# A change to a kernel

A Trainium2 kernel in Tile. Each change is traced through the code before it is run; then its result is given, and at the end why.

## The inputs

From the reference program:

~~~python
D_MODEL = 1024
BATCH = 1
SEQ = 512
DEPTH = 1
CTX_LEN = 256
GRID_W = 64
N_HEADS = 16
N_KV_HEADS = 4
GROUP = N_HEADS // N_KV_HEADS
HEAD_DIM = D_MODEL // N_HEADS
ATTN_WIDTH = N_HEADS * HEAD_DIM
KV_WIDTH = N_KV_HEADS * HEAD_DIM
WINDOW = 128
Q_BLOCK = 128
ROPE_BASE = 10000.0
CONV_WIDTH = D_MODEL
CONV_SIZE = 3
N_EXPERTS = 16
EXPERT_FF = D_MODEL
CAPACITY_FACTOR = 2
N_MOD = 6
IN_WIDTH = ATTN_WIDTH + 2 * KV_WIDTH + 3 * CONV_WIDTH + 2 * D_MODEL
EPS = 1e-6
NEG_INF = -1e30
CHUNK = 64
EXPAND = 2
E_A = EXPAND * D_MODEL // 2
E_B = EXPAND * D_MODEL // 2
A_GROUPS = 8
A_BLOCK = 128
B_GROUPS = 8
CONV_WIDTH_2 = 31
PLE_DIM = 256
NORM_EPS = 1e-6
LN_EPS = 1e-5
N_IN = 3 * E_A + 3 * E_B + 2 * D_MODEL
SPLIT_IDX = [E_A, 2 * E_A, 3 * E_A, 3 * E_A + E_B, 3 * E_A + 2 * E_B,
             3 * E_A + 3 * E_B, 3 * E_A + 3 * E_B + D_MODEL]
_drawn_inputs = setup_inputs
def setup_inputs(seed=0):
    out = dict(first_inputs(seed))
    for name, value in second_inputs(seed + 1).items():
        if name != "x":
            out[name + "_2"] = value
    return out
def setup_inputs(seed=0):
    import zlib
    import numpy as np
    out = dict(_drawn_inputs(seed))
    spreads = {}
    factors = {'ctx': 4.488,
     'b_mod': 2.902,
     'norm1_g': 6.328,
     'attn_sink': 8.0,
     'norm2_g': 28.949,
     'final_norm_g': 2.942,
     'b_in_2': 5.691,
     'a_ln_g_2': 22.746,
     'a_ln_b_2': 56.334,
     'a_bs_2': 8.874,
     'b_conv_b_2': 8.0,
     'b_gn_g_2': 16.178,
     'b_gn_b_2': 43.548,
     'ple_norm_g_2': 38.319,
     'c_ctx': 2.89}
    for name, (base, spread) in spreads.items():
        noise = np.random.default_rng([zlib.crc32(name.encode()), seed]).standard_normal(out[name].shape)
        drawn = base * np.exp(spread * noise) if base else spread * noise
        out[name] = jnp.asarray(drawn.astype(out[name].dtype))
    for name, factor in factors.items():
        out[name] = (out[name] * factor).astype(out[name].dtype)
    return out
~~~

## The kernel

This version passes the check below. Parts that the changes do not touch are left out, as marked.

~~~python
from contextlib import ExitStack
import numpy as np
import concourse.bass as bass
import concourse.tile as tile
from concourse import mybir
from concourse._compat import with_exitstack
F32 = mybir.dt.float32
F32R = mybir.dt.float32r
BF16 = mybir.dt.bfloat16
AF = mybir.ActivationFunctionType
OP = mybir.AluOpType
PSUM = bass.MemoryType.PSUM
T, D, L, HD, NE, CAP = 512, 1024, 256, 64, 16, 64
KT = D // 128
NT = T // 128
# ... lines 16 to 50 left out
def tile_two_blocks(ctx: ExitStack, tc: tile.TileContext, a, out):
    nc = tc.nc
    ACT, DVE, PE, POOL, SP = nc.scalar, nc.vector, nc.tensor, nc.gpsimd, nc.sync
    ctx.enter_context(tc.manual_schedule())
    cp = ctx.enter_context(tc.tile_pool(name="cp", bufs=1))
# ... lines 56 to 58 left out
    def big(name, shape, dt=F32):
        return bp.tile([128] + shape, dt, name=name, tag="B")
    def flat(name):
        v = a[name]
        if len(v.shape) > 1:
            names = " ".join(f"d{i}" for i in range(len(v.shape)))
            v = v.rearrange(f"{names} -> ({names})")
        return v
    def rows(name):
        v = flat(name)
        return v.rearrange("(r p) -> r p", p=128), v.shape[0] // 128
# ... lines 70 to 77 left out
    def bank(name="pb", shape=(512,), dt=F32):
        return cur["ps"].tile([128] + list(shape), dt, name=name, tag="b")
# ... lines 80 to 90 left out
    xb = [big(f"x{i}", [2, D]) for i in range(2)]
    cb = big("ctx", [2, D])
    SP.dma_start(out=xb[0], in_=x_d[:, 0:2])
    for i, n in enumerate(("c", "c_ctx")):
        SP.dma_start(out=vc[8 * i:8 * i + 8], in_=rows(n)[0])
    SP.dma_start(out=xb[1], in_=x_d[:, 2:4])
# ... lines 97 to 100 left out
    vt_ = big("vrows", [4, 128])
    vt = [vt_[:, i] for i in range(4)]
    loads = []
    for gi, g in enumerate(groups):
        r = 0
        for n in g:
            v, k = rows(n)
            loads.append((vt[gi][r:r + k], v))
            col[n] = (gi, r)
            r += k
        used.append(r)
# ... lines 112 to 118 left out
    def mod_load(n):
        w = ep.tile([128, KT, 256], F32, name="wm", tag="wm")
        SP.dma_start(out=w, in_=w_mod[:, n * 256:n * 256 + 256].rearrange("(k p) n -> p k n", p=128))
# ... lines 122 to 132 left out
    def brows(tag, name, off=0, n=D, q=None):
# ... lines 134 to 141 left out
    def power(dst):
        POOL.tensor_tensor(dst, dst, mhalf.to_broadcast(list(dst.shape)), op=OP.pow)
# ... lines 144 to 149 left out
        p_ = bank()
# ... lines 151 to 154 left out
    class Weights:
# ... lines 156 to 159 left out
        def load(self, upto):
            while self.nd <= min(upto, len(self.specs) - 1):
                w, c0 = self.specs[self.nd][:2]
                k = w.shape[0] // 128
                n = 2048 // k
                raw = wp.tile([128, k, n], F32, name="wr", tag="wr")
                SP.dma_start(out=raw, in_=w[:, c0:c0 + n].rearrange("(k p) n -> p k n", p=128))
                self.raw[self.nd] = raw
                self.nd += 1
        def begin(self):
# ... lines 170 to 178 left out
            sh = list(raw.shape[1:])
            if kind in self.allocs:
                hi, lo = self.allocs[kind](sh)
            else:
                hi = wp.tile([128] + sh, F32R, name="wh", tag="wh")
                lo = wp.tile([128] + sh, F32R, name="wl", tag="wl")
# ... lines 185 to 187 left out
        def steps(self, i, n=4, lo_engine=None):
# ... lines 189 to 191 left out
            def step(j, second):
# ... lines 193 to 195 left out
                k = raw.shape[1] // n
# ... lines 197 to 214 left out
    class Split:
        def __init__(self, name, n, alloc=None, k=KT):
            alloc = alloc or big
# ... lines 218 to 229 left out
        PE.matmul(ps, ah, bh, start=first, stop=False)
        PE.matmul(ps, ah, bl, start=False, stop=False)
        PE.matmul(ps, al, bh, start=False, stop=last)
    def gemm_ct(ps, w, m, xs, nk=KT):
        wh, wl = w
        ms = slice(m * 128, m * 128 + 128)
        for k in range(nk):
            mm3(ps, wh[:, k, ms], wl[:, k, ms], xs.hi(k), xs.lo(k), k == 0, k == nk - 1)
            yield
    def gemm_tc(ps, w, t, xs, nk=KT):
        wh, wl = w
        ts = slice(t * 128, t * 128 + 128)
        for k in range(nk):
            mm3(ps, xs.hi(k, ts), xs.lo(k, ts), wh[:, k], wl[:, k], k == 0, k == nk - 1)
            if k % 2:
                yield
    def run(gen):
        for _ in gen:
            pass
    RATE = 1.8
    class Filler:
        def __init__(self):
            self.q, self.late, self.acc = [], [], 0.0
        def add(self, gen):
            self.q.append(gen)
        def defer(self, steps, fn):
            self.late.append([steps, fn])
# ... lines 257 to 263 left out
        def fill(self, n):
            while n > 0 and self.q:
                try:
                    next(self.q[0])
# ... lines 268 to 281 left out
        def run(self, gen):
            for _ in gen:
                self.tick()
    F = Filler()
    p_ = bank()
# ... lines 287 to 293 left out
        p_ = bank()
# ... lines 295 to 297 left out
        p_ = bank("pb", (256,))
# ... lines 299 to 306 left out
        p_ = bank("pb", (256,))
# ... lines 308 to 314 left out
    xt = [big(f"xt{i}", [4, 512]) for i in range(2)]
# ... lines 316 to 318 left out
    def unit(t0, between=lambda: None):
# ... lines 320 to 322 left out
        rstd(rs[:, t0:t0 + 2], ss[:, t0:t0 + 2], D, 1e-6)
# ... lines 324 to 332 left out
    for g in range(4):
        if g < 3:
            specs.append((w_in, 256 * (g + 1)))
        for c in (1536, 3584, 2560):
            specs.append((w_in, c + 256 * g))
            if len(mods) > 8:
                specs.append(mods.pop(0))
    for j in range(4):
        for p_ in ((w_in, 4608 + 256 * j), (w_pa1, 256 * j), (w_in, 5632 + 256 * j), (w_pc1, 256 * j)):
            specs.append(p_)
            if j in (1, 2):
                specs.append(mods.pop(0))
# ... lines 345 to 354 left out
    SP.dma_start(out=cb, in_=a["ctx"][0].rearrange("(t p) d -> p t d", p=128))
# ... lines 356 to 361 left out
        p_ = bank()
# ... lines 363 to 369 left out
        p_ = bank("pb", (2, 256))
# ... lines 371 to 384 left out
    def modulated(dst, t_, k, i):
        sc, sh = ga1[:, k, i:i + 1], modc[:, k, i:i + 1]
        l = full[:, nfull[0] % 2, 0:t_.shape[-1]]
# ... lines 388 to 393 left out
        for p_ in banks:
# ... lines 395 to 428 left out
    SP.dma_start(out=cst2, in_=a["consts"][:, nc0:CL["cmask"].start])
    sink = cp.tile([128, 16], F32, name="sink")
    SP.dma_start(out=sink, in_=brow("attn_sink", 0, 16))
    wr_ = cp.tile([128, KT, 16], F32, name="wr_")
    SP.dma_start(out=wr_.rearrange("p (q k) e -> p q (k e)", k=2), in_=a["w_router"][0].rearrange("(q p k) e -> p q (k e)", p=128, k=2))
# ... lines 434 to 489 left out
    sp = pa.enter_context(tc.tile_pool(name="spA", bufs=2, reuse_waits="tile"))
# ... lines 491 to 507 left out
    def k_post(part):
        pk = kacc[part].rearrange("p (t c) -> p t c", t=2)
        kst = big("kst", [2, 4, 2, 2, 64], F32R)
        kr = pk.rearrange("p t (h d) -> p t h d", d=64) if part == 2 else rope(pk, 2 * part)
# ... lines 512 to 516 left out
    def k_T(part, kst):
        for g in range(4):
            p_ = bank("pT", (2, 2, 128), F32R)
# ... lines 520 to 539 left out
    oT = [big(f"oT{i}", [4, 512]) for i in range(2)]
    yT = [big(f"yT{i}", [4, 512]) for i in range(2)]
# ... lines 542 to 547 left out
    def q_group(g):
        i, w = nextw()
        nxt = W.steps(i + 1)
        qT = big("qT", [4, 512], F32R)
        qTs[g] = qT
        def q_T(tp, qst):
            for hp in range(2):
                p_ = bank("pT", (2, 2, 128), F32R)
# ... lines 556 to 562 left out
        for tp in range(2):
            pq = bank("pq", (2, 256))
            for j in range(2):
                for s, _ in enumerate(gemm_tc(pq[:, j], w, 2 * tp + j, hx)):
                    ahead(nxt, 8 * tp + 4 * j + s)
                    yield
# ... lines 569 to 573 left out
    def ct_chunk(xs, post, hooks=None):
# ... lines 575 to 577 left out
        for m in range(2):
            p_ = bank()
            for s, _ in enumerate(gemm_ct(p_, w, m, xs)):
# ... lines 581 to 583 left out
                yield
# ... lines 585 to 617 left out
    def mod_hooks(h, dst, add, after):
        w = []
        def step(k):
            if not w:
                w.append(nextw()[1])
# ... lines 623 to 636 left out
        p_ = bank("pb", (4,))
# ... lines 638 to 641 left out
    def conv_posts(j):
        zt = []
        def post_u(m, p_):
            if not m:
                zt.append(sp.tile([128, 2, 514], F32, name="zs", tag="zs", bufs=1))
# ... lines 647 to 663 left out
    class Block:
# ... lines 665 to 677 left out
        def scores(self, i):
# ... lines 679 to 691 left out
            self.P.append(p_)
# ... lines 693 to 706 left out
        def values(self):
# ... lines 708 to 710 left out
            for kk in range(nk + 1):
                last = pt
                if kk < nk:
                    p_ = bank("pT", (4, 128))
# ... lines 715 to 718 left out
                yield
# ... lines 720 to 726 left out
    def order():
        n = 0
        for g in range(4):
            if g < 3:
                yield q_group(g + 1)
            for post in conv_posts(g):
# ... lines 733 to 737 left out
                yield ct_chunk(hx, post, hooks)
# ... lines 739 to 743 left out
    F.run(q_group(0))
# ... lines 745 to 748 left out
    for n, new in enumerate(blocks):
# ... lines 750 to 753 left out
        for i in range(5):
# ... lines 755 to 759 left out
            next(vals, None)
# ... lines 761 to 774 left out
    def big2(name, shape, dt=F32):
        return bp2.tile([128] + shape, dt, name=name, tag="B2")
    def tmp(name="t", shape=(512,), dt=F32):
        return tp.tile([128] + list(shape), dt, name=name, tag="t")
    one = gp.tile([128, 128], F32, name="one")
    DVE.memset(one, 1.0)
    def gate_start(tag, off):
        g_ = gp.tile([128, D], F32, name=tag, tag=tag)
        DVE.memset(g_, 0.0)
        ACT.dma_start(out=g_[0:1], in_=bass.AP(tensor=a["b_mod"].tensor, offset=a["b_mod"].offset + off,
                                               ap=[[0, 1], [1, D]]))
        return g_
    def gate_row(dst):
        p_ = bank()
        PE.matmul(p_, one, dst, start=True, stop=True)
        ACT.activation(dst, p_, AF.Copy)
    os_ = Split("os", 512, big2)
    ys_ = Split("ys", 512)
    mg_ = []
    def bigm(name, shape, dt):
        mg_.append(0)
        return (big2 if len(mg_) in (1, 3) else big)(name, shape, dt)
# ... lines 797 to 800 left out
    elist = [(wmats[w][e][256 * q:256 * q + 256], 2, D) for p in range(8) for w in range(3)[:2 if p == 7 else 3]
             for q in range(4) for e in (2 * p, 2 * p + 1)]
    lasts = [[(0, 4), (4, 4)], [(0, 2), (2, 2), (4, 2), (6, 2)]]
    elist += [(wmats[2][e][128 * k:128 * (k + nk), 512 * n:512 * n + 512], nk, 512) for n in range(2)
              for k, nk in lasts[n] for e in (14, 15)]
    epools = {"B": bp, "B2": bp2, "wr": wp, "wh": wp, "wl": wp}
    etiles = []
    def eload(tags):
        for tag in tags.split():
            i = len(etiles)
            if i < len(elist) and not (tag == "wr" and i >= len(elist) - 14):
                w, k, nc_ = elist[i]
                if tag == "X":
                    t_ = [gp.tile([128, D], F32, name="ewa", tag="g1b"),
                          cp.tile([128, CL["cmask"].start - nc0], F32, name="ewb", tag="cst2")[:, 0:D]]
                    for j in range(2):
                        SP.dma_start(out=t_[j], in_=w.rearrange("(p k) n -> p k n", k=2)[:, j])
                    etiles.append((t_, tag))
                    continue
                t_ = epools[tag].tile([128, 2048], F32, name="ew", tag=tag)
                t_ = t_[:, 0:k * nc_].rearrange("p (k n) -> p k n", k=k)
                for j in range(0, k, 2):
                    SP.dma_start(out=t_[:, j:j + 2], in_=w[128 * j:128 * j + 256].rearrange("(p k) n -> p k n", k=2))
                etiles.append(([t_[:, j] for j in range(k)], tag))
    g1b, g2b = gate_start("g1b", 2048), gate_start("g2b", 5120)
    for j in range(4):
# ... lines 827 to 837 left out
        for q, (xs, post) in enumerate(((hx, gate), (os_, proj_a), (hx, gate), (ys_, proj_c))):
# ... lines 839 to 843 left out
            if j == 1 and q == 0:
                eload("B2 B")
# ... lines 846 to 848 left out
            run(ct_chunk(xs, post, hooks))
    xr = [big(f"xr{i}", [2, D]) for i in range(2)]
    W.load(len(specs) - 2)
    for i in range(2):
        SP.dma_start(out=xr[i], in_=x_d[:, 2 * i:2 * i + 2])
    def xrow(t, s=slice(None)):
        return xr[t // 2][:, t % 2, s]
    def half(n):
        return slice(n * 512, n * 512 + 512)
# ... lines 858 to 864 left out
    def router_prep():
        p_ = bank("pb", (16,))
        for k in range(KT):
            PE.matmul(p_, sh2[:, k:k + 1].to_broadcast([128, 128]), wr_[:, k], start=(k == 0), stop=(k == KT - 1))
        DVE.tensor_copy(rb, p_)
        DVE.tensor_mul(wr_, wr_, ga2[:, :, None].to_broadcast([128, KT, 16]))
    aff = gp.tile([128, NT, 32], F32, name="aff")
    DVE.memset(aff, 0.0)
    DVE.tensor_copy(aff[:, :, 16], C("tok"))
    x1_d = dp.tile([T, D], F32, name="x1_d")
    s1 = cp.tile([128, 4], F32, name="s1")
    sq1 = cp.tile([128, NT, 2], F32, name="sq1")
    lg = gp.tile([128, NT, 16], F32, name="lg")
    ra = tp.tile([128, 512], F32, name="ra", tag="t")
    rb_ = tp.tile([128, 512], F32, name="rb_", tag="t")
    l01, l012, l3 = rb_[:16, 0:64], rb_[:16, 192:257], rb_[:16, 257:322]
    DVE.memset(rb_[:16, 192:193], 3.0)
    DVE.memset(rb_[:16, 257:258], 3.0)
    pp = ra[:, 384:512].rearrange("p (t c) -> p t c", t=NT)
    tri_ = cp.tile([128, 512], BF16, name="tri_", tag="sT")
    tri, ones = tri_[:, 0:128], tri_[:, 128:256]
    ge = tri_[:, 256:384].rearrange("p (t c) -> p t c", t=NT)
    DVE.tensor_scalar(tri, C("mask")[:, 256:384], 0.0, None, op0=OP.is_equal)
    DVE.memset(ones, 1.0)
    def top64(src, work, dst):
        at = [src]
        def step(r):
            m8 = dst[:, 8 * r:8 * r + 8]
            DVE.max(out=m8, in_=at[0])
            if r < 7:
                DVE.match_replace(out=work, in_to_replace=m8, in_values=at[0], imm_value=-1.0)
                at[0] = work
        return [lambda r=r: step(r) for r in range(8)]
    def small(name, n):
        return cp.tile([128, n], F32, name=name, tag=name, bufs=2)
    def post_x1(t, s_, pv):
        DVE.tensor_mul(pv, pv, g1b[:, s_])
        DVE.tensor_add(xrow(t, s_), pv, xrow(t, s_))
    xTs = {}
    def half_T(t, n):
        p_ = bank("pT", (4, 128))
        for i in range(4):
            PE.transpose(p_[:, i], xrow(t, dcol(4 * n + i)), ident)
        xTs[t] = tmp("xT", (4, 128))
        if n and t == NT - 1:
            DVE.tensor_copy(xTs[t], p_)
        else:
            ACT.activation(xTs[t], p_, AF.Copy)
        ACT.activation(bank("jk"), xrow(t, half(n)), AF.Square, accum_out=sq1[:, t, n:n + 1])
        if n:
            DVE.tensor_add(s1[:, t:t + 1], sq1[:, t, 0:1], sq1[:, t, 1:2])
            rstd(s1[:, t:t + 1], s1[:, t:t + 1], D, 1e-6)
            DVE.tensor_copy(aff[:, t, 17:18], s1[:, t:t + 1])
            ACT.dma_start(out=x1_d[t * 128:t * 128 + 128], in_=xrow(t))
    def half_mm(t, n):
        pl = bank("pl", (16,))
        for i in range(4):
            PE.matmul(pl, xTs[t][:, i], wr_[:, 4 * n + i], start=(i == 0), stop=(i == 3))
        l = lg[:, t]
        if not n:
            DVE.tensor_copy(l, pl)
            return
        DVE.tensor_add(l, l, pl)
        DVE.scalar_tensor_tensor(l, l, s1[:, t:t + 1], rb, op0=OP.mult, op1=OP.add)
        mx = small("mx", 2)
        DVE.tensor_reduce(mx[:, 0:1], l, axis=mybir.AxisListType.X, op=OP.max)
        DVE.tensor_scalar(mx[:, 0:1], mx[:, 0:1], -1.0, None, op0=OP.mult)
        ACT.activation(l, l, AF.Exp, bias=mx[:, 0:1], accum_out=mx[:, 1:2])
        DVE.reciprocal(mx[:, 1:2], mx[:, 1:2])
        DVE.tensor_scalar(aff[:, t, :16], l, mx[:, 1:2], None, op0=OP.mult)
    def router_aff(t):
        pt = bank("pt", (128,))
        PE.transpose(pt[:16, :], aff[:, t, 0:16], ident)
        dst = (ra[:16, 0:128], ra[:16, 128:256], rb_[:16, 64:192], ra[:16, 256:384])[t]
        DVE.tensor_copy(dst, pt[:16, :])
    rank01 = top64(ra[:16, 0:256], ra[:16, 0:256], l01)
    rank012 = top64(rb_[:16, 0:192], rb_[:16, 0:192], l012[:, 1:65])
    rank3 = top64(ra[:16, 256:384], ra[:16, 256:384], l3[:, 1:65])
    def ranks(l, n):
        for f in l[:n]:
            f()
# ... lines 946 to 998 stand in the diff
    pc = ExitStack()
    psC = pc.enter_context(tc.tile_pool(name="psC", bufs=2, space=PSUM, reuse_waits="tile"))
    cur["ps"] = psC
    def bank3(name):
        return psC.tile([128, 2, 512], F32, name=name, tag="s2", bufs=3)
    ranks(rank012, 8)
    ranks(rank3, 8)
# ... lines 1006 to 1021 stand in the diff
        PE.matmul(cnt[:, t + 1:], ones, ge[:, t, None, :].to_broadcast([128, NT - 1 - t, 32]), start=False, stop=False)
    for t in range(NT):
        PE.matmul(cnt[:, :, 16:32], ones, ge[:, t, None, 0:16].to_broadcast([128, NT, 16]), start=False,
                  stop=(t == NT - 1))
# ... lines 1026 to 1034 stand in the diff
        DVE.tensor_tensor(Gu[p].rearrange("p t (e s) -> p t e s", e=2),
                          C("iota")[:, None, None, :].to_broadcast([128, NT, 2, 64]),
                          post[:, :, 2 * p:2 * p + 2, None].to_broadcast([128, NT, 2, 64]), op=OP.is_equal)
    onehot(0)
    Gs = tmp("Gs", (NT, 128))
    DVE.tensor_mul(Gs, Gu[0], s1[:, :, None].to_broadcast([128, NT, 128]))
    onehot(1)
    def gather(k0, n):
        p_ = bank("pg", (n, 128))
        for d in range(n):
            for t in range(NT):
                PE.matmul(p_[:, d], xrow(t, dcol(k0 + d)), Gs[:, t], start=(t == 0), stop=(t == NT - 1))
        for d in range(n):
            k = k0 + d
            ACT.activation(xe[:, 0, k], p_[:, d], AF.Identity, bias=sh2[:, k:k + 1], scale=ga2[:, k:k + 1])
    gt_ = cp.tile([128, 8], F32, name="gt_")
    sl = cp.tile([128, 8], F32, name="sl")
    ix = cp.tile([128, 8], mybir.dt.uint32, name="ix")
    def gates(p):
        p_ = bank("pg", (18,))
        for t in range(NT):
            PE.matmul(p_, Gu[p][:, t], aff[:, t, 0:18], start=(t == 0), stop=(t == NT - 1))
        if p:
            DVE.tensor_copy(ix[:, p:p + 1], p_[:, 16:17])
            DVE.tensor_copy(sl[:, p:p + 1], p_[:, 17:18])
        for e in range(2):
            es = slice(64 * e, 64 * e + 64)
            DVE.tensor_copy(gt_[es, p:p + 1], p_[es, 2 * p + e:2 * p + e + 1])
        if p:
            r = xe[:, p % 2].rearrange("p k c -> p (k c)")
            POOL.indirect_dma_start(out=r, out_offset=None, in_=x1_d,
                                    in_offset=bass.IndirectOffsetOnAxis(ap=ix[:, p:p + 1], axis=0))
            ACT.activation(r, r, AF.Copy, scale=sl[:, p:p + 1])
    def slots(p, n):
        r = xe[:, p % 2].rearrange("p k c -> p (k c)")
        p_ = bank("pg", (4, 128))
        for i in range(4):
            PE.transpose(p_[:, i], r[:, dcol(4 * n + i)], ident)
        for i in range(4):
            k = 4 * n + i
            DVE.tensor_scalar(xe[:, p % 2, k], p_[:, i], ga2[:, k:k + 1], sh2[:, k:k + 1], op0=OP.mult, op1=OP.add)
# ... lines 1076 to 1082 stand in the diff
        ACT.activation(GT[0][:, p % 4], p_, AF.Copy)
    def pair_gemm(ps, i0, lhs, side=()):
        for q in range(4):
            for f in side[q:q + 1]:
                f()
            tiles = [etiles[i0 + 2 * q + e][0] for e in range(2)]
            for kk in range(2):
                k = 2 * q + kk
                for n in range(2):
                    for e in range(2):
# ... lines 1093 to 1099 stand in the diff
        p_ = bank("pg")
        lhs = GT[0][:, p % 4, t * 128:t * 128 + 128]
        if p == 7 and n:
            PE.matmul(p_, lhs.bitcast(F32), ylast, start=True, stop=True)
        else:
            PE.matmul(p_, lhs, ybuf[p][:, 0, n * 512:n * 512 + 512], start=True, stop=False)
            PE.matmul(p_, lhs, ybuf[p][:, 1, n * 512:n * 512 + 512], start=False, stop=True)
        DVE.tensor_add(xrow(t, half(n)), p_, xrow(t, half(n)))
    def combine(p, ts):
        for t in ts:
            for n in range(2):
                combine_half(p, t, n)
    def put_y(p, py, ns=(0, 1)):
        yt = {}
        for n in ns:
            yt[n] = tmp("yt")
            DVE.scalar_tensor_tensor(yt[n], py[n] if type(py) is list else py[:, n], gt_[:, p:p + 1], g2b[:, half(n)], op0=OP.mult, op1=OP.mult)
            ACT.activation(ybuf[p][:, 0, half(n)], yt[n], AF.Copy)
        for n in ns:
            DVE.tensor_sub(ybuf[p][:, 1, half(n)], yt[n], ybuf[p][:, 0, half(n)].bitcast(F32))
    ae = cp.tile([128, NT, 2], F32, name="ae")
    sq4 = cp.tile([128, NT, 2, 2], F32, name="sq4")
    xf = []
    def xrow2(t, s=slice(None)):
        return xf[t // 2][:, t % 2, s]
    def x2_half(t, n, tile_):
        combine_half(7, t, n)
        DVE.tensor_mul(xrow2(t, half(n)), xrow(t, half(n)), fng[:, half(n)])
        for i, row in enumerate((xrow, xrow2)):
            ACT.activation(tile_("sqx"), row(t, half(n)), AF.Square, scale=D ** -0.5,
                           accum_out=sq4[:, t, n, i:i + 1])
    w2 = a["w_in_2"][0]
    U0, V0, ZA0, AB0, AG0, ZB0, GA0, GB0 = (i * D for i in range(8))
    specs = []
    for j in range(4):
        specs += [(w2, AG0 + 256 * j), (w2, AB0 + 256 * j)]
    specs += [(w2, V0 + 256 * j) for j in range(4)]
    for j in range(4):
        specs += [(w2, U0 + 256 * j), (w2, ZA0 + 256 * j)]
    for j in range(4):
        specs += [(w2, GA0 + 256 * j), (a["w_pa_2"][0], 256 * j)]
    specs += [(w2, GB0 + 256 * j) for j in range(4)]
    specs += [(w2, ZB0 + 256 * j) for j in range(4)]
    specs += [(a["w_pb_2"][0], 256 * j) for j in range(4)]
    specs += halves(a["w_out_2"][0], "mx") + halves(a["w_ple_gate_2"][0])
    W = Weights(specs, {"mx": lambda sh: (big3("wxh", sh, F32R), big("wxl", sh, F32R))})
    ci[0] = 0
    lead[0] = 1
    cmat = identr
    rsel = None
    for p in range(8):
        i0 = 24 * p
        def xlhs(k, e):
            return xe[:, p % 2, k, 64 * e:64 * e + 64]
        pa_ = bank3("pa_")
        side = []
        if p == 0:
            gather(0, 2)
            side = [lambda q=q: gather(2 * q, 2) for q in (1, 2, 3)]
        else:
            side = [lambda: None] + [lambda t=t: combine(p - 1, t) for t in ((0,), (1,), (2, 3))]
        pair_gemm(pa_, i0, xlhs, side)
        hb = big("hb", [2, D])
        for n in range(2):
# ... lines 1164 to 1169 stand in the diff
        slots_T(p)
        for n in range(2):
            p_ = bank("pg", (4, 128))
            for i in range(4):
                PE.transpose(p_[:, i], hb[:, 0, dcol(4 * n + i)], ident)
            d_ = hb[:, 1, n * 512:n * 512 + 512].rearrange("p (a b) -> p a b", b=128)
            if n:
                DVE.tensor_copy(d_, p_)
            else:
                ACT.activation(d_, p_, AF.Copy)
        if p < 6:
            onehot(p + 2)
        side = []
# ... lines 1183 to 1188 stand in the diff
            ACT.dma_start(out=fng, in_=brow("final_norm_g", 0, D))
        py = bank3("py")
        def hlhs(k, e):
            return hb[:, 1, k * 128 + 64 * e:k * 128 + 64 * e + 64]
        if p < 7:
            pair_gemm(py, i0 + 16, hlhs, side)
            ybuf[p] = big("yb", [2, D], F32R)
            put_y(p, py)
            continue
        i0 += 16
        W.load(1)
        py = [py[:, 0], bank3("py1")[:, 0]]
        xf.extend(big(f"xf{i}", [2, D]) for i in range(2))
        strip = gp.tile([128, 128], F32R, name="strip", tag="post")
        rsel = strip[0:64, 96:104]
        DVE.tensor_scalar(strip, ident, 0.0, None, op0=OP.mult)
        for z in range(2):
            DVE.tensor_scalar(strip[:, 31 + 32 * z:32 + 32 * z], ident[:, 0:1], 0.0, 1.0 / 128, op0=OP.mult, op1=OP.add)
        DVE.tensor_add(rsel, ident[0:64, 0:8], ident[0:64, 32:40])
        DVE.tensor_scalar(cmat, ident, -1.0 / 128, None, op0=OP.add)
        ybuf[p] = big("yb", [2, D], F32R)
        for n in range(2):
            for q, (k0, nk) in enumerate(lasts[n]):
                if n and q == 2:
                    for t in range(2):
                        x2_half(t, 0, tmp)
                if n and q == 3:
                    for t in range(2, NT):
                        x2_half(t, 0, tmp)
                tiles = [etiles[i0 + e][0] for e in range(2)]
                i0 += 2
                for k in range(k0, k0 + nk):
                    for e in range(2):
                        PE.matmul(py[n][64 * e:64 * e + 64], hlhs(k, e), tiles[e][k - k0], start=(k == 0),
                                  stop=(k == KT - 1), tile_position=(0, 64 * e))
            if n:
                ylast = hb[:, 0, half(1)]
                DVE.scalar_tensor_tensor(ylast, py[1], gt_[:, p:p + 1], g2b[:, half(1)], op0=OP.mult, op1=OP.mult)
            else:
                put_y(p, py, [n])
    pc.close()
    pq2.close()
    cv = ctx.enter_context(tc.tile_pool(name="cv", bufs=9, reuse_waits="tile"))
    bp3 = ctx.enter_context(tc.tile_pool(name="bp3", bufs=4, reuse_waits="tile"))
    tq = ctx.enter_context(tc.tile_pool(name="tq", bufs=3, reuse_waits="tile"))
    cur["ps"] = ctx.enter_context(tc.tile_pool(name="psD", bufs=8, space=PSUM, reuse_waits="tile"))
    def big3(name, shape, dt=F32):
        return bp3.tile([128] + shape, dt, name=name, tag="B3")
    def tm(name="t", shape=(512,)):
        return tq.tile([128] + list(shape), F32, name=name, tag="t")
    bvb = cst3[:, 0:D]
    st = gp.tile([128, NT, 4, 6], F32, name="st")
    mv = cp.tile([128, NT, 2], F32, name="mv")
    v = [big(f"v{i}", [2, D]) for i in range(2)]
    def v_chunk(j):
        i, w = nextw()
        nxt = W.steps(i + 1)
        for tp_ in range(2):
            p_ = bank("pv", (2, 256))
            for jj in range(2):
                for s, _ in enumerate(gemm_tc(p_[:, jj], w, 2 * tp_ + jj, h2)):
                    ahead(nxt, 8 * tp_ + 4 * jj + s)
                    yield
            d_ = v[tp_][:, :, 256 * j:256 * j + 256]
            DVE.tensor_add(d_, p_, bvb[:, 256 * j:256 * j + 256][:, None, :].to_broadcast([128, 2, 256]))
            ACT.activation(d_, d_, AF.Gelu_apprx_tanh)
            for jj in range(2):
                DVE.bn_stats(st[:, 2 * tp_ + jj, j], v[tp_][:, jj, 256 * j:256 * j + 256])
    dg = cv.tile([128, NT, 128], F32, name="dg", tag="cv")
    jk = cv.tile([128, 512], F32, name="jk", tag="cv")
    def x2_stats(t):
        DVE.scalar_tensor_tensor(ae[:, t, 0:1], sq4[:, t, 0, 0:1], 1e-6, sq4[:, t, 1, 0:1], op0=OP.add, op1=OP.add)
        DVE.tensor_add(ae[:, t, 1:2], sq4[:, t, 0, 1:2], sq4[:, t, 1, 1:2])
        DVE.scalar_tensor_tensor(ae[:, t, 1:2], ae[:, t, 0:1], 1e-6, ae[:, t, 1:2], op0=OP.mult, op1=OP.add)
        power(ae[:, t])
    def x2_diag(t):
        DVE.tensor_scalar(dg[:, t], ident, ae[:, t, 1:2], None, op0=OP.mult)
    def xf_row(t):
        ACT.activation(xrow2(t), xrow2(t), AF.Copy, scale=ae[:, t, 0:1])
    w0 = W.steps(0)
    def w0_do(n):
        for _ in range(n):
            w0.pop(0)()
    hT = {}
    def h2_T(t, k):
        if not t:
            hT[k] = bank("hT", (NT, 128))
        PE.matmul(hT[k][:, t], xrow2(t, slice(k * 128, k * 128 + 128)), dg[:, t], start=True, stop=True)
    def h2_put(k):
        p_ = hT.pop(k).rearrange("p a b -> p (a b)")
        g_ = column("norm_g_2", k)
        ACT.activation(h2.hi(k), p_, AF.Copy, scale=g_)
        DVE.scalar_tensor_tensor(h2.lo(k), p_, g_, h2.hi(k).bitcast(F32), op0=OP.mult, op1=OP.subtract)
    K0 = 6
    for t in range(NT):
        x2_half(t, 1, lambda name: jk)
        if t:
            x2_stats(t - 1)
        if t > 1:
            x2_diag(t - 2)
    h2 = Split("h2", 512)
    for t in range(2):
        for k in range(K0):
            h2_T(t, k)
    x2_stats(NT - 1)
    x2_diag(NT - 2)
    for k in range(K0):
        h2_T(NT - 2, k)
    w0_do(2)
    x2_diag(NT - 1)
    for k in range(K0):
        h2_T(NT - 1, k)
        h2_put(k)
        if k in (1, 3):
            w0_do(2)
    def first_chunk(post):
        i, (wh, wl) = 0, W.parts[0]
# ... lines 1306 to 1308 left out
        for k in range(KT):
            if k == 6:
                W.parts.pop(0)
            for z, (w_, x_) in enumerate(((wh, h2.hi), (wl, h2.hi), (wh, h2.lo))):
# ... lines 1313 to 1329 left out
    cmk = cst3[:, D + 192:D + 320]
    def spatial_load():
        POOL.dma_start(out=wsb[:, 0], in_=a["a_ws_2"][0].rearrange("g i j -> i g j"))
        POOL.dma_start(out=wsb[:, 1].rearrange("p a b -> p (a b)"), in_=brow("a_bs_2", 0, D))
        POOL.dma_start(out=cmk, in_=a["consts"][:, CL["cmask"]])
        POOL.dma_start(out=bvb, in_=brow("b_in_2", V0, D))
    def spatial_mask():
        DVE.tensor_mul(wsb[:, 0], wsb[:, 0], cmk[:, None, :].to_broadcast([128, 8, 128]))
    def spatial_T(n):
        p_ = bank("pT", (4, 128))
# ... lines 1340 to 1342 left out
    def spatial_bias(n):
        p2 = bank("pT", (4, 128))
# ... lines 1345 to 1380 left out
        p_ = bank()
# ... lines 1382 to 1394 left out
    def conv_bg(ct):
        gn = dict(zip((2, 7, 11, 16), gn_steps(ct - 1))) if ct else {}
        for k in range(31):
            BG.append([conv_tap(ct, k), gn.get(k)])
# ... lines 1399 to 1432 left out
    def mix(names):
        n = [0]
        def f(name, shape, dt=F32):
            n[0] += 1
            return (big3 if names[n[0] - 1] else big)(name, shape, dt)
# ... lines 1438 to 1463 left out
    ma = [big(f"ma{i}", [4, 512]) for i in range(2)]
# ... lines 1465 to 1490 left out
    run(ct_chunk(h2, post_gb, {1: [gl[0]], 4: [gl[1]], 6: [gl[2]], 10: [gl[3]], 13: [gn_rstd]}))
    yb = Split("yb", 512, mix((1, 1, 0, 0)))
    for j in range(4):
# ... lines 1494 to 1506 left out
        run(ct_chunk(h2, post_zb, hooks))
    m2 = Split("m2", 512)
    for j in range(4):
# ... lines 1510 to 1515 left out
        run(ct_chunk(yb, post_pb))
# ... lines 1517 to 1524 left out
    def norm3(t):
# ... lines 1526 to 1529 left out
        for n in range(2):
            DVE.scalar_tensor_tensor(x3r[t][n], xrow2(t, half(n)), r, plg[:, half(n)], op0=OP.mult, op1=OP.mult)
    def put_x3(t):
        ts = slice(t * 128, t * 128 + 128)
        for n in range(2):
            p_ = bank("pT", (4, 128))
# ... lines 1536 to 1539 left out
    def post_x3(n, t, cs, p_):
        DVE.tensor_add(xrow2(t, half(n)), p_, xrow2(t, half(n)))
        ACT.activation(tm("jk"), xrow2(t, half(n)), AF.Square, scale=D ** -0.5, accum_out=sq2[:, t, n:n + 1])
# ... lines 1543 to 1547 left out
    pwt = [big(f"pw{i}", [2, D]) for i in range(2)]
    for i in range(2):
        SP.dma_start(out=pwt[i], in_=pw_d[:, 2 * i:2 * i + 2])
# ... lines 1551 to 1558 left out
    def square_x4(t, cs, i):
        ACT.activation(tm("jk")[:, 0:cs.stop - cs.start], xrow2(t, cs), AF.Square, scale=D ** -0.5,
                       accum_out=sq3[:, t, i:i + 1])
    def finish(t):
# ... lines 1563 to 1567 left out
        DVE.scalar_tensor_tensor(xrow2(t, half(1)), xrow2(t, half(1)), r, fgb[:, half(1)], op0=OP.mult, op1=OP.mult)
        SP.dma_start(out=out_d[:, t, half(1)], in_=xrow2(t, half(1)))
        ACT.activation(xrow2(t, half(0)), xrow2(t, half(0)), AF.Copy, scale=r)
        SP.dma_start(out=out_d[:, t, half(0)], in_=xrow2(t, half(0)))
# ... lines 1572 to 1576 left out
    def post_x4b(t, cs, p_):
# ... lines 1578 to 1584 left out
        elif cs.stop < D:
# ... lines 1586 to 1594 left out
_INS = ['x', 'c', 'ctx', 'c_ctx', 'w_mod', 'b_mod', 'norm1_g', 'w_in', 'attn_sink', 'conv_w', 'w_proj_attn',
        'w_proj_conv', 'w_out', 'norm2_g', 'w_router', 'w_exp_gate', 'w_exp_up', 'w_exp_down', 'final_norm_g',
        'p_2', 'norm_g_2', 'w_in_2', 'b_in_2', 'a_ln_g_2', 'a_ln_b_2', 'a_ws_2', 'a_bs_2', 'b_conv_w_2',
        'b_conv_b_2', 'b_gn_g_2', 'b_gn_b_2', 'w_pa_2', 'w_pb_2', 'w_out_2', 'ple_norm_g_2', 'w_ple_gate_2',
        'w_ple_2', 'final_g_2']
def kernel(**inputs):
# ... lines 1601 to 1605 left out
    aps = {n: nc.dram_tensor(n, v.shape, mybir.dt.from_np(v.dtype), kind="ExternalInput").ap()
           for n, v in arrays.items()}
    out = nc.dram_tensor("out", (1, T, D), F32, kind="ExternalOutput").ap()
# ... lines 1609 to 1612 left out
~~~

## The check

Each version is built for the chip and then run in the instruction-level simulator with its race detector on. The run must end, and the outputs must be finite and agree with the reference within bounds. A version can fail by a data race, a semaphore race, a deadlock, NaN or inf, wrong values, a read of memory that it has not written, or a refusal by the build. The simulator fills memory that was never written with NaN and refuses most reads of bytes that still belong to an earlier tile. Tile gives a tile its slot at its first write; tiles of one tag take their slots in the order in which the code first writes them, while other ready work may be reordered; a deadlock over slots is found when the kernel is built. The race detector takes semaphore waits and drains, with what follows from them, as order. Queue order serves between TensorE's matmuls and transposes, except in the row-tile case below; on another engine it does not order a compute instruction's write after an earlier compute instruction's read, whatever the distance. It also counts as data races, when nothing orders them, two engines on one PSUM bank and 32-partition quadrant, reads included; two matmuls from different row tiles of one tiling mode into one bank and quadrant; and two Pool instructions in which different Q7 cores both read or both write the same 16 partitions, the cores being counted from each operand's start partition. A wait on an engine's compute instruction covers its earlier compute instructions. Most reads of SBUF or PSUM bytes last written under another tensor's name are refused, padding included.

## Change 1, to the kernel above

~~~diff
--- before.py
+++ after.py
@@ -946,53 +946,55 @@
         del l[:n]
     pw_d = dp.tile([128, NT, D], F32, name="pw_d")
     pw = {}
+    PW = 3
     def pw_load():
-        pw["p"] = big("pk", [2, NT * 256])
-        pw["w"] = big("wpl", [2, D])
-        SP.dma_start(out=pw["p"][:, 0].rearrange("p (t k) -> p t k", t=NT),
-                     in_=a["p_2"][0, 0].rearrange("(t p) k -> p t k", p=128))
-        SP.dma_start(out=pw["w"], in_=a["w_ple_2"][0].rearrange("(k p) n -> p k n", p=128))
+        if not pw:
+            pw["p"] = big("pk", [2, NT * 256])
+            SP.dma_start(out=pw["p"][:, 0].rearrange("p (t k) -> p t k", t=NT),
+                         in_=a["p_2"][0, 0].rearrange("(t p) k -> p t k", p=128))
+        else:
+            pw["w"] = big("wpl", [2, D])
+            SP.dma_start(out=pw["w"], in_=a["w_ple_2"][0].rearrange("(k p) n -> p k n", p=128))
     def pw_T():
         for k in range(2):
-            p_ = bank("pT", (NT, 128))
+            p_ = bank("pg", (NT, 128))
             for t in range(NT):
                 PE.transpose(p_[:, t], pw["p"][:, 0, t * 256 + k * 128:t * 256 + k * 128 + 128], ident)
             ACT.activation(pw["p"][:, 1, k * 512:k * 512 + 512], p_.rearrange("p a b -> p (a b)"), AF.Copy)
     def pw_tile(i):
         t, n = i // 2, i % 2
-        p_ = bank("pw")
+        p_ = bank("pg")
         for k in range(2):
             PE.matmul(p_, pw["p"][:, 1, k * 512 + t * 128:k * 512 + t * 128 + 128], pw["w"][:, k, half(n)],
                       start=(k == 0), stop=(k == 1))
-            yield
-        o = pw["o"][t // 2][:, 2 * (t % 2) + n]
+        o = pw["p"][:, 0, half(n)]
         ACT.activation(o, p_, AF.Copy)
         ACT.dma_start(out=pw_d[:, t, half(n)], in_=o)
-        yield
     def x1_put(n):
         return lambda t, cs, p_: post_x1(t, slice(512 * n + cs.start, 512 * n + cs.stop), p_)
     tc512(mg, x1_put(0), WIDE,
-          {2: [router_prep], 8: [pw_load], 9: [lambda: eload("B B B B B2 B2 B2 B2")],
+          {2: [router_prep], 9: [lambda: eload("B B B B B B B2 B2 B2 B2")],
            23: [lambda: half_T(0, 0)], 25: [lambda: half_mm(0, 0)], 27: [lambda: half_T(1, 0)],
            29: [lambda: half_mm(1, 0)], 31: [lambda: half_T(2, 0)]})
     tc512(mg, x1_put(1), DEEP,
-          {1: [lambda: half_mm(2, 0)], 3: [lambda: half_T(3, 0)], 5: [lambda: half_mm(3, 0)], 8: [pw_T],
+          {1: [lambda: half_mm(2, 0)], 3: [lambda: half_T(3, 0)], 5: [lambda: half_mm(3, 0)],
            13: [lambda: half_T(0, 1)], 15: [lambda: half_mm(0, 1)], 16: [lambda: eload("wr wr wh wl")],
            17: [lambda: half_T(1, 1)], 18: [lambda: router_aff(0)], 19: [lambda: half_mm(1, 1)],
            22: [lambda: router_aff(1)], 24: [lambda: ranks(rank01, 3)], 25: [lambda: half_T(2, 1)],
            26: [lambda: ranks(rank01, 3)], 27: [lambda: half_mm(2, 1)], 28: [lambda: ranks(rank01, 2)],
            30: [lambda: router_aff(2)], 31: [lambda: ranks(rank012, 1)]}, True, False)
-    eload("B wh wl B2")
+    eload("wh wl B B2 B2 X")
     xe = big("xe", [2, KT, 128])
-    pw["o"] = [xe.rearrange("p a (c b) s -> p (a c) (b s)", c=2), big2("pwo", [4, 512])]
-    gpw = pw_tile(0)
-    next(gpw)
+    def warm2(n):
+        p_ = bank("wm", (256,))
+        for i in range(n):
+            PE.matmul(p_, ones, tri_[:, 0:256], start=(i == 0), stop=(i == n - 1))
+    warm2(6)
     half_T(NT - 1, 1)
     ranks(rank012, 2)
+    warm2(4)
     half_mm(NT - 1, 1)
-    run(gpw)
-    gpw = pw_tile(1)
-    next(gpw)
+    warm2(12)
     ranks(rank012, 2)
     router_aff(NT - 1)
     pb.close()
@@ -1006,16 +1008,12 @@
     thr = cp.tile([16, 1], F32, name="thr")
     DVE.tensor_tensor(ra[:16, 0:65], l012, l3[:, ::-1], op=OP.min)
     DVE.tensor_reduce(thr, ra[:16, 0:65], axis=mybir.AxisListType.X, op=OP.max)
-    run(gpw)
-    for i in range(2, 6):
-        run(pw_tile(i))
+    warm2(32)
     rt = bank3("rt")
     PE.transpose(rt[:, 0, 0:16], thr.to_broadcast([16, 128]), ident[:16, :16])
     th = rt[:, 0, None, 0:16].to_broadcast([128, NT, 16])
     DVE.tensor_tensor(ge[:, :, 0:16], aff[:, :, 0:16], th, op=OP.is_gt)
     DVE.tensor_tensor(ge[:, :, 16:32], aff[:, :, 0:16], th, op=OP.is_equal)
-    gpw = pw_tile(6)
-    next(gpw)
     cnt = rt[:, 1, 0:128].rearrange("p (t c) -> p t c", t=NT)
     PE.matmul(cnt, tri, ge, start=True, stop=False)
     for t in range(NT - 1):
@@ -1026,9 +1024,7 @@
     DVE.tensor_tensor(pp, ge, cnt, op=OP.mult)
     post = gp.tile([128, NT, 32], F32, name="post", tag="post")
     DVE.tensor_tensor(post[:, :, 0:16], pp[:, :, 0:16], pp[:, :, 16:32], op=OP.add)
-    run(gpw)
-    run(pw_tile(7))
-    eload("B B X B2")
+    warm2(12)
     Gu = {}
     def onehot(p):
         Gu[p] = tmp("Gu", (NT, 128))
@@ -1076,7 +1072,7 @@
     GT = []
     def slots_T(p):
         if not p:
-            GT.append(big("GT", [4, 512], F32R))
+            GT.append(big2("GT", [4, 512], F32R))
         p_ = bank("pg", (512,))
         for t in range(NT):
             PE.transpose(p_[:, t * 128:t * 128 + 128], Gu[p][:, t], ident)
@@ -1093,7 +1089,11 @@
                         PE.matmul(ps[64 * e:64 * e + 64, n], lhs(k, e), tiles[e][kk][:, n * 512:n * 512 + 512],
                                   start=(k == 0), stop=(k == KT - 1), tile_position=(0, 64 * e))
             for i in range(i0 + 2 * q, i0 + 2 * q + 2):
-                if i not in (5, 14, 20):
+                if i in (7, 11, 21):
+                    continue
+                if i // 24 == PW and etiles[i][1] == "B" and len(pw) < 2:
+                    pw_load()
+                else:
                     eload(etiles[i][1])
     ybuf = {}
     def combine_half(p, t, n):
@@ -1164,6 +1164,10 @@
             ACT.activation(hb[:, 0, n * 512:n * 512 + 512], pa_[:, n], AF.Silu)
         pu = bank3("pu")
         side = [lambda: gates(p + 1) if p < 7 else None, lambda: gates(0) if not p else None]
+        if p == PW + 1:
+            side += [pw_T]
+        if p == PW + 2:
+            side[1:] = [lambda i=i: pw_tile(i) for i in (2, 3, 4)]
         pair_gemm(pu, i0 + 8, xlhs, side)
         for n in range(2):
             DVE.tensor_mul(hb[:, 0, n * 512:n * 512 + 512], pu[:, n], hb[:, 0, n * 512:n * 512 + 512])
@@ -1183,6 +1187,10 @@
         if p < 7:
             slots(p + 1, 0)
             side = [lambda: None, lambda: slots(p + 1, 1)]
+            if p == PW + 1:
+                side += [lambda: pw_tile(0), lambda: pw_tile(1)]
+            if p == PW + 2:
+                side += [lambda: (pw_tile(5), pw_tile(6)), lambda: (pw_tile(7), eload("B B"))]
         if p == 5:
             fng = gp.tile([128, D], F32, name="fng", tag="g1b")
             cst3 = cp.tile([128, CL["cmask"].start - nc0], F32, name="cst3", tag="cst2")
~~~

### Trace

1. The diff in order.
 - `PW = 3`. `pw_load` is split: its first call allocates and loads `pk`, its second `wpl` (tag B).
 - `pw_T` and `pw_tile` use `bank("pg")`. The yields go, and the staging area `o` becomes `pw["p"][:, 0, half(n)]`.
 - Hooks: `pw_load` and `pw_T` go, and the eload at hook 9 has six B and four B2.
 - The next eload is `"wh wl B B2 B2 X"`. The tile `pwo` goes, and `warm2` matmuls come in.
 - The later `eload("B B X B2")` goes. `GT` moves from `big` to `big2`.
 - `pair_gemm` skips 7, 11, 21 and calls `pw_load` in p=3.
 - Side lists of p=4 and p=5 get `pw_T`, the eight `pw_tile` calls and `eload("B B")`.

2. Does `warm2` read unwritten bytes? It reads `ones` = `tri_[:,128:256]` and `tri_[:,0:256]`. `DVE.tensor_scalar(tri, ...)` and `DVE.memset(ones, 1.0)` fill both. `ge` starts at 256, outside the read. The output [128,256] fp32 is 1 KiB of one bank, start at the first matmul and stop at the last. Nobody reads it, and the next PE writer of that slot follows in queue order, within the full-array mode. The last two calls come after `cur["ps"] = psC`: 2 banks of tag b plus 3×2 of s2 make 8. This closes.

3. Tags by expert index, taking the printed eloads as complete: 0 B2, 1 to 7 B, 8 to 11 B2, 12 and 13 wr, 14 wh, 15 wl, 16 wh, 17 wl, 18 B, 19 and 20 B2, 21 X. The skips 7, 11, 21 are thus B, B2 and X. Index 21 must be skipped, since its slot becomes `fng` at p=5. The old skips 5, 14, 20 were B, B and X under the old order, so the reading agrees with both versions.

4. Do the loads suffice? `elist` has 7·24+16+12 = 196 entries. Attempts: 22 initially, 184 in pair_gemm, minus 3 skips, minus 2 for `pw_load`, plus 2 in p=5, giving 203. The wr refusal can strike at most twice, leaving 201. The lead falls from 22 to 19, to 17 in p=3, and returns to 19. Every index is loaded before it is used. This closes.

5. B slots in steady state: 7 experts, `xe`, two `xr`, and `hb` or `yb` by turns, 11. The old count was 6 experts with `GT`, also 11. The first `hb` takes the slot of index 7. At the tail, `yb` is written with at most 7 experts, two `xr` and `hb`: 11. `xf` is written with at most four experts left: 10. No extra slot is demanded.

6. B2: index 0, 8 to 11, 19 and 20 are 7 experts, as before. `mg` has had its last read when 19 and 20 are requested. `GT` is first written after the p=0 `pu` gemm, when index 11 has been consumed and not reloaded. Its birth is sound; its last use is in step 10.

7. Is X too early? It takes the tags `g1b` and `cst2`. The last use of `g1b` is `post_x1` in the second tc512, before the eload. Between the new and old places the printed lines use no `C(...)`; `C("iota")` follows the old place too, so it cannot lie in `cst2`. The home of `rb` is left out. No overwrite shows.

8. The pw data. In p=3, `i // 24 == 3` and the tag B give `pk` on the first hit and `wpl` on the second; `len(pw) < 2` stops a third. `pk[:,0]` gets 4·256 = 1024 elements. In p=4, `pw_T` reads all of them and writes both halves of `[:,1]`. Then `pw_tile(0)` and `(1)` overwrite `[:,0]`. The WAR against the transposes crosses PE to ACT within one tile, and Tile records it. Each later `o` in the same half waits for the DMA that reads it. The calls are 0, 1 in p=4, then 2, 3, 4, then 5, 6 and 7 in p=5: eight, so `pw_d` is complete. ACT reads PSUM and issues the DMA, both legal.

9. Does `eload("B B")` hang? It waits for `pk` and `wpl`. Their last accessors are the matmuls and the ACT DMA of tile 7, all issued before and needing nothing from the two new loads. At W.load(1), wr experts have index at most 181, all consumed before 184. This also closes.

10. The last use of `GT`. `combine_half` reads `lhs = GT[0][:, p % 4, ...]`, and `x2_half(t, 1, lambda name: jk)` calls it with p=7 for t=0 to 3. Those calls stand after `pc.close()` and `pq2.close()` and after `cv`, `bp3` and `tq` are opened. Is `bp2` among the closed pools? Its opening is left out. The new pools take at least 9·2 + 4·8 + 3·2 = 56 KiB, as much as seven B2 slots. B at 11·8 = 88 KiB, B2 at 56 and wr, wh, wl at 48 already make 192 KiB of the about 208 KiB that the Trainium skill's SBUF page calls usable, before cp and gp. So 56 KiB more could hardly open with `bp2` live. Old `GT` lay in B, which remains open, as do `ylast` (in `hb`) and `ybuf[7]`. New `GT` lies in B2.

11. What happens to the read? `jk` is written by ACT at t=0, and `dg` by DVE at t=2, while `GT` is read for t=1, 2, 3. If either lies over `GT`'s slot, the matmul meets bytes that have changed owner. If the release still counts the later readers, `jk` merely waits for four PE matmuls, which need only psD banks, and no cycle forms. The slot of `GT`, once that of index 11, is not printed.

12. Weighing. Loads, slots, pw data and warm matmuls hold. The single weak place is `GT`, a B2 tile whose four last reads follow what appears to be the closing of its pool. The forecast is a refused read of bytes that no longer belong to it. A pass remains quite possible if the addresses miss or the release waits.

Verdict before the run: it reads memory that it has not written, or goes out of bounds (chance of passing: 46 in 100).

### Result

The version passed the check.

## Why change 1 passed

A near version was refused by the build:

~~~text
AssertionError: matmul output free dimension mismatch: expected 1024 (rhs free dimension), but got 512
  line 1619, in kernel: tile_two_blocks(tc, aps, out)
  line 1231, in tile_two_blocks: PE.matmul(py[n][64 * e:64 * e + 64], hlhs(k, e), tiles[e][k - k0], start=(k == 0),
~~~

From that version to this one:

~~~diff
--- before.py
+++ after.py
@@ -1090,5 +1090,5 @@
                                   start=(k == 0), stop=(k == KT - 1), tile_position=(0, 64 * e))
             for i in range(i0 + 2 * q, i0 + 2 * q + 2):
-                if i in (7, 11, 17):
+                if i in (7, 11, 21):
                     continue
                 if i // 24 == PW and etiles[i][1] == "B" and len(pw) < 2:
@@ -1225,5 +1225,4 @@
                         x2_half(t, 0, tmp)
                 tiles = [etiles[i0 + e][0] for e in range(2)]
-                print("DBG",i0,len(etiles),[x.shape for x in tiles[0]],len(elist),lasts)
                 i0 += 2
                 for k in range(k0, k0 + nk):
~~~

The skip list in `pair_gemm` could most easily have broken. Index 21 is the tag X expert. The branch `if tag == "X":` makes two full tiles of width D = 1024 and never narrows them to `nc_`. `if i in (7, 11, 21): continue` ends that chain at its first use.

The near version skipped 17, a wl slot, so 21 was reloaded as X. Counting the printed loads, the chain runs 21, 40, 59, 78. The two `pw_load` calls fall at 75 and 80, so it goes on 18 further to 96, then by 17 to 113, 130 and 147, and after `eload("B B")` in p=5 by 19 to 166 and 185. Entries 184 to 187 are each four row slabs of 512 columns from `lasts`. A [512, 512] block has as many elements as the two [128, 1024] tiles together, which is likely why the load was not refused first. The matmul with `tiles[e][k - k0]` then met 1024 columns against 512. The message names no tag, but from index 184 on every other branch narrows its tile to `nc_` = 512, so only an X tile can give 1024. The rule, equal free dimensions, comes from the message.

Skipping 21 also leaves the slots of `g1b` and `cst2` free for `fng` and `cst3` at p=5. What the live X chain would do there was not run.

For `GT`, the slots that follow the closed pools carry `reuse_waits="tile"`, and a release depends on all accessors, so the late reads stay protected, likely.

On a chip. No chip run of this version is shown, and a pass in the simulator leaves that open.

The trace in hindsight. Step 10 inferred from a space sum that `bp2` closes before the last `combine_half(7, t, 1)`, which may be true. Step 12 then made that closing a refused read, though no step showed one.

Step 11 had already put the answer down: if the release counts the later readers, `jk` waits and no cycle forms. The printed code supports this branch. `cv`, `bp3` and `tq` are opened with `reuse_waits="tile"`, and a tile's release depends on every access. The four PE reads through `lhs = GT[0][:, p % 4, ...]` wait on neither `jk` nor `dg`. Their results go to `bank("pg")` in a pool of 8 banks, so the wait can end. The open question should have closed there.

Step 3 was right that 21 must be skipped, but gave only the `fng` reason. It did not follow the X chain to the 512-column tail, where the near version failed. Its tag table, and the counts 196, 203 and 201, hold on recount.

To carry over. When preload order or a skip list changes, tabulate tag by index and follow each special tag to the tail, comparing its tile width with the last blocks. For a tile read after its pool may have closed, check whether the next pools wait for its readers before forecasting a refused read.
